# A change to a kernel

A Trainium2 kernel in Tile for eight cores. Each change is traced through the code before it is run; then its result is given, and at the end why.

## The inputs

From the reference program:

~~~python
D_MODEL = 1024
BATCH = 1
SEQ = 1024
DEPTH = 1
MEM_LEN = 256
EPS = 1e-6
NEG_INF = -1e30
CONV_DIM = D_MODEL
CONV_KERNEL = 31
SSD_INNER = 2 * D_MODEL
SSD_HEAD_DIM = 64
SSD_HEADS = SSD_INNER // SSD_HEAD_DIM
SSD_GROUPS = 4
SSD_STATE = 128
SSD_CONV = 4
SSD_CHUNK = 128
SSD_XBC = SSD_INNER + 2 * SSD_GROUPS * SSD_STATE
ATTN_HEADS = 16
ATTN_KV_HEADS = 4
ATTN_HEAD_DIM = 64
ATTN_DIM = ATTN_HEADS * ATTN_HEAD_DIM
ATTN_KV_DIM = ATTN_KV_HEADS * ATTN_HEAD_DIM
ATTN_WINDOW = 128
ATTN_BLOCK = 128
REL_BUCKETS = 32
REL_MAX_DIST = 128
XATTN_HEADS = 4
XATTN_HEAD_DIM = D_MODEL // XATTN_HEADS
N_BRANCH = 3
MLP_HIDDEN = 4 * D_MODEL
OFF_CONV = 0
OFF_Z = OFF_CONV + 2 * CONV_DIM
OFF_XBC = OFF_Z + SSD_INNER
OFF_DT = OFF_XBC + SSD_XBC
OFF_Q = OFF_DT + SSD_HEADS
OFF_K = OFF_Q + ATTN_DIM
OFF_V = OFF_K + ATTN_KV_DIM
OFF_GATE = OFF_V + ATTN_KV_DIM
IN_COLS = OFF_GATE + N_BRANCH * D_MODEL
kernel_name = "hybrid_conv_ssd_swa_gated_trunk"
~~~

The reference program's inputs, by name, type and shape, before any split over the cores:

~~~text
x: bfloat16 [1, 1024, 1024]
mem: bfloat16 [1, 256, 1024]
rel_table: bfloat16 [32, 16]
norm_mix: bfloat16 [1, 1024]
w_in: bfloat16 [1, 1024, 11808]
gate_bias: bfloat16 [1, 3, 1024]
conv_dw_w: bfloat16 [1, 31, 1024]
conv_dw_b: bfloat16 [1, 1024]
conv_ln_g: bfloat16 [1, 1024]
conv_ln_b: bfloat16 [1, 1024]
w_conv_out: bfloat16 [1, 1024, 1024]
ssd_conv_w: bfloat16 [1, 4, 3072]
ssd_conv_b: bfloat16 [1, 3072]
ssd_dt_bias: bfloat16 [1, 32]
ssd_A_log: bfloat16 [1, 32]
ssd_D: bfloat16 [1, 32]
ssd_norm_g: bfloat16 [1, 2048]
w_ssd_out: bfloat16 [1, 2048, 1024]
attn_q_norm: bfloat16 [1, 64]
attn_k_norm: bfloat16 [1, 64]
attn_sinks: bfloat16 [1, 16]
w_attn_out: bfloat16 [1, 1024, 1024]
w_mix_out: bfloat16 [1, 1024, 1024]
norm_xattn: bfloat16 [1, 1024]
norm_mem: bfloat16 [1, 1024]
w_xq: bfloat16 [1, 1024, 1024]
w_xkv: bfloat16 [1, 1024, 2048]
xattn_q_norm: bfloat16 [1, 256]
xattn_k_norm: bfloat16 [1, 256]
w_xo: bfloat16 [1, 1024, 1024]
norm_mlp: bfloat16 [1, 1024]
w_mlp_up: bfloat16 [1, 1024, 4096]
w_mlp_down: bfloat16 [1, 4096, 1024]
~~~

## The kernel

This version passes the check below. Parts that the changes do not touch are left out, as marked.

~~~python
import math
import numpy as np
import concourse.bass as bass
from concourse import mybir
from concourse.kernels.custom_comms.mesh import (
    tile_mesh_allgather_device,
    tile_mesh_alltoall_device,
)
F32 = mybir.dt.float32
F16 = mybir.dt.float16
BF16 = mybir.dt.bfloat16
ACT = mybir.ActivationFunctionType
ALU = mybir.AluOpType
AX = mybir.AxisListType
PSUM = bass.MemoryType.PSUM
GROUPS = [list(range(8))]
EPS = 1e-6
NEG = -1e30
O_Z = 2048
O_XBC = 4096
O_DT = O_XBC + 3072
O_Q = O_DT + 32
O_K = O_Q + 1024
O_V = O_K + 256
O_G = O_V + 256
# ... lines 26 to 51 left out
def kernel(tc, ins, outs):
    nc = tc.nc
    out = outs[0]
    PE, V, S, G, SP = nc.tensor, nc.vector, nc.scalar, nc.gpsimd, nc.sync
    def bcast3(ap2, n):
        return ap2.unsqueeze(2).to_broadcast([ap2.shape[0], ap2.shape[1], n])
    def bmid(ap2, n):
        return ap2.unsqueeze(1).to_broadcast([ap2.shape[0], n, ap2.shape[1]])
# ... lines 60 to 62 left out
    with es:
        es.enter_context(tc.manual_schedule(engines={mybir.EngineType.SP}))
        const = es.enter_context(tc.tile_pool(name="const", bufs=1))
        arena = es.enter_context(tc.tile_pool(name="arena", bufs=1))
        psum = es.enter_context(tc.tile_pool(name="psum", bufs=2, space=PSUM))
        dram = es.enter_context(tc.tile_pool(name="dram", bufs=1, space=bass.MemoryType.DRAM))
        def mm(shape=(128, 512), dt=F32, name="mm"):
            return psum.tile(list(shape), dt, tag="mm", bufs=2, name=name)
        def tr(shape, dt=F16, name="tr"):
            return psum.tile(list(shape), dt, tag="tr", bufs=3, name=name)
        def sm(shape, dt=F32, name="sm"):
            return psum.tile(list(shape), dt, tag="sm", bufs=3, name=name)
        class Reg:
            def __init__(self, start, size):
                self.cur, self.end, self.tags = start, start + size, {}
            def t(self, shape, dt, name, bufs=1):
                if name not in self.tags:
                    nb = int(np.prod(shape[1:])) * mybir.dt.size(dt)
                    nb = (nb + 31) // 32 * 32
                    self.tags[name] = self.cur
                    self.cur += nb * bufs
                    assert self.cur <= self.end, (name, self.cur, self.end)
                return arena.tile(list(shape), dt, name=name, tag=f"{name}_{self.tags[name]}", bufs=bufs,
                                  offset=self.tags[name])
            def sub(self, size):
                r = Reg(self.cur, size)
                self.cur += size
                assert self.cur <= self.end, (self.cur, self.end)
                return r
        KB = 1024
# ... lines 93 to 105 left out
        SYNC, NOSYNC = mybir.DependencyClass.Sync, mybir.DependencyClass.NoSync
        def order(later, first, kind, why):
            tc.add_manual_dep(later.ins, first.ins.name,
                              mybir.DependencyInfo(kind, mybir.DependencyReason.DATA), reason=why)
        big = []
        def big_load(dst, src):
            d = SP.dma_start(out=dst, in_=src)
            if len(big) >= 2:
                order(d, big[-2], SYNC, "few loads in flight")
            big.append(d)
            return d
        def unit(slot, src, kb=8, after=(None, None)):
            w = arena.tile([128, kb, 8192 // kb], BF16, name=f"w{slot}", tag=f"w{slot}", offset=unit_off[slot])
            srck = src.rearrange("(k p) c -> p k c", p=128)
            for h in range(2):
                hk = slice(h * kb // 2, (h + 1) * kb // 2)
                d = big_load(w[:, hk, :], srck[:, hk, :])
                if after[h] is not None:
                    order(d, after[h], SYNC, "the exchange goes first")
            return w
        xown = keep.t([128, 1024], BF16, "xown")
        S.dma_start(out=xown[:], in_=ins["x"][0])
        gmix = early.t([1, 1024], BF16, "gmix")
        S.dma_start(out=gmix[:], in_=ins["norm_mix"][0:1, :])
        warm = const.tile([128, 1], F32, name="warm")
        V.memset(warm[:], 0.0)
        S.activation(warm[:], warm[:], ACT.Exp)
        oneb = const.tile([1, 128], BF16, name="oneb")
        V.memset(oneb[:], 1.0)
        relt = const.tile([33, 2], BF16, name="relt")
# ... lines 136 to 138 left out
        vq = const.tile([2, 2, 64], BF16, name="vq")
# ... lines 140 to 153 left out
        sink = const.tile([128, 2], BF16, name="sink")
        SP.dma_start(out=sink[:], in_=ins["attn_sinks"][0:1, :].partition_broadcast(128))
        sv = const.tile([128, 3, 4], BF16, name="sv")
# ... lines 157 to 159 left out
        id32 = const.tile([128, 128], F32, name="id32")
        V.memset(id32[:], 1.0)
        G.affine_select(out=id32[:], in_=id32[:], pattern=[[-1, 128]], compare_op=ALU.is_equal,
                        fill=0.0, base=0, channel_multiplier=1)
        id16 = const.tile([128, 128], F16, name="id16")
        V.tensor_copy(id16[:], id32[:])
        idb = const.tile([128, 128], BF16, name="idb")
        V.tensor_copy(idb[:], id32[:])
        mhalf = const.tile([128, 32], F32, name="mhalf")
        V.memset(mhalf[:], -0.5)
        def rstd_of(dst, ss, n, eps=EPS, eng=V):
            w = ss.shape[-1]
            eng.tensor_scalar(dst, ss, 1.0 / n, eps, ALU.mult, ALU.add)
            return G.tensor_tensor(out=dst, in0=dst, in1=mhalf[:, 0:w], op=ALU.pow)
        evac_i = [0]
        def evac(dst, src):
            evac_i[0] += 1
            if evac_i[0] % 2:
                return S.copy(dst, src)
            else:
                return V.tensor_copy(dst, src)
        ss_o = keep.t([128, 32], F32, "ss_o")
        rs_o = keep.t([128, 32], F32, "rs_o")
        uTs = [prj.t([128, 8, 512], F16, f"uT{j}") for j in range(2)]
        uTo = prj.t([128, 8, 128], F16, "uTo")
        pows, tps = [], []
        def norm_stat(src, ss, rs, reg, after=None):
            junk = reg.t([128, 1024], F16, "njunk")
            sq_ = S.activation(junk[:], src, ACT.Square, accum_out=ss)
            if after is not None:
                order(sq_, after, NOSYNC, "comes late")
            pows.append(rstd_of(rs, ss, 1024))
        def norm_T(src, g, rs, dst, reg, ev=None, pp=None):
            u = reg.t([128, 1024], F16, "nu")
            for j in range(2):
                js = slice(j * 512, (j + 1) * 512)
                V.scalar_tensor_tensor(u[:, js], src[:, js], rs, g[j], ALU.mult, ALU.mult)
                pt = (pp or tr)([128, 4, 128], F16, name="pt")
                for k in range(4):
                    tps.append(PE.transpose(pt[:, k, :], u[:, (4 * j + k) * 128:(4 * j + k + 1) * 128], id16[:]))
                last = (ev or evac)(dst[:, 4 * j:4 * j + 4, :], pt[:])
            return last
        norm_stat(xown[:], ss_o[:, 0:1], rs_o[:, 0:1], early)
        gps = [sm([128, 512], F32, name="gps") for _ in range(2)]
        for j in range(2):
            PE.matmul(gps[j][:], lhsT=oneb[:], rhs=gmix[:, j * 512:(j + 1) * 512], start=True, stop=True)
        uTo_done = norm_T(xown[:], [g[:] for g in gps], rs_o[:, 0:1], uTo[:], early, ev=V.tensor_copy)
        rv_ps = sm([2, 384], F32, name="rv_ps")
        order(PE.matmul(rv_ps[:], lhsT=relt[:], rhs=onehot[:], start=True, stop=True), tps[7], NOSYNC, "own rows first")
        rv = early.t([2, 384], BF16, "rv")
        S.copy(rv[:], rv_ps[:])
        vq_ps = sm([128, 2], BF16, name="vq_ps")
        order(PE.transpose(vq_ps[:], vq[:].rearrange("p a b -> p (a b)"), idb[0:2, 0:2]), tps[7], NOSYNC,
              "own rows first")
        gq = const.tile([128, 2], F32, name="gq")
        V.tensor_copy(gq[:], vq_ps[:])
        ggk = const.tile([128, 1], F32, name="ggk")
# ... lines 217 to 225 left out
        GATHER, SWAP = "R P F -> S P R F", "R P S F -> S P R F"
        def send(i, dst, src, **kw):
            return i, cc.remote_dma_broadcast_einops(dst, src, remote_sem=cc.sems[i], **kw), dst
        def receive(x):
            cc.wait_inc(cc.sems[x[0]], x[1], acquire=[x[2]])
# ... lines 231 to 234 left out
        def uT_blk(t, k):
            return uTs[k // 4][:, t, (k % 4) * 128:(k % 4 + 1) * 128]
        def uT_half(n, k):
            return uTs[k // 4][:, 4 * n:4 * n + 4, (k % 4) * 128:(k % 4 + 1) * 128]
        rvd = dram.tile([2, 384], BF16, name="rvd")
# ... lines 240 to 246 left out
        vrow = const.tile([128, 128], BF16, name="vrow")
# ... lines 248 to 250 left out
        d = SP.dma_start(out=wch[:, :, 256:512], in_=win[:, :, bass.ds(pid * 256 + O_XBC, 256)])
        order(d, uTo_done, SYNC, "the gather of uT goes first")
        for b in range(2):
            SP.dma_start(out=vrow[32 + 4 * b:36 + 4 * b, :], in_=scw[:, bass.ds(pid * 256 + b * 128, 128)])
# ... lines 255 to 280 left out
        flag = const.tile([128, 2], F32, name="flag")
# ... lines 282 to 284 left out
        vrow2 = const.tile([40, 128], BF16, name="vrow2")
# ... lines 286 to 289 left out
        tri32 = const.tile([128, 128], F32, name="tri32")
        V.memset(tri32[:], 1.0)
        G.affine_select(out=tri32[:], in_=tri32[:], pattern=[[1, 128]], compare_op=ALU.is_ge,
                        fill=0.0, base=0, channel_multiplier=-1)
        nmask = const.tile([128, 128], F32, name="nmask")
        V.tensor_scalar(nmask[:], tri32[:], 1.0, -NEG, ALU.subtract, ALU.mult)
        jm = const.tile([128, 128], BF16, name="jm")
# ... lines 297 to 299 left out
        colz = const.tile([128, 1], F32, name="colz")
        V.memset(colz[:], 1.0)
        V.memset(colz[0:1, :], 0.0)
        lnq = const.tile([128, 1], F32, name="lnq")
        V.memset(lnq[:], math.log(0.25))
        onec = const.tile([128, 1], F32, name="onec")
        V.memset(onec[:], 1.0)
        sv32 = const.tile([128, 3, 4], F32, name="sv32")
        order(V.tensor_copy(sv32[:], sv[:]), uTo_done, NOSYNC, "sv comes late")
        aexp = const.tile([128, 4], F32, name="aexp")
        S.activation(aexp[:], sv32[:, 1, :], ACT.Exp)
# ... lines 311 to 313 left out
        dtr = const.tile([128, 8, 4], F32, name="dtr")
        ssq = const.tile([128, 8, 3], F32, name="ssq")
        rsq = const.tile([128, 8, 3], F32, name="rsq")
# ... lines 317 to 319 left out
        def row_part(t, ks):
            if t not in row_ps:
                row_ps[t] = (mm, sm)[t % 2]((128, 260), name="prow")
            for k in ks:
                m_ = PE.matmul(row_ps[t][:], lhsT=uT_blk(t, k), rhs=wqkd[:, k, :], start=k == 0, stop=k == 7)
            row_mm.append(m_)
        for t in range(4):
            row_part(t, range(4))
        def row(t):
            row_part(t, range(4, 8) if t < 4 else range(8))
            ps = row_ps[t]
            row_ev.append(S.copy(qk[:, t, :], ps[:, 0:192]))
            V.tensor_copy(vv[:, t, :], ps[:, 192:256])
            row_v.append(V.tensor_tensor(out=dtr[:, t, :], in0=ps[:, 256:260], in1=sv32[:, 0, :], op=ALU.add))
            V.tensor_scalar(vz[:, t, :], vv[:, t, :], colz[:], None, ALU.mult)
            sqj = early.t([128, 192], F32, "sqj", bufs=2)
            S.activation(sqj[:], qk[:, t, :], ACT.Square)
            V.tensor_reduce(ssq[:, t, :], sqj[:].rearrange("p (h d) -> p h d", h=3), AX.X, ALU.add)
            if t % 2:
                rstd_of(rsq[:, t - 1:t + 1, :].rearrange("p a b -> p (a b)"),
                        ssq[:, t - 1:t + 1, :].rearrange("p a b -> p (a b)"), 64)
        sendAt = keep.t([128, 8, 128], F16, "sendAt")
        qT = att.t([128, 2, 1024], F16, "qT")
        order(G.memset(qT[:], 0.0), jm_done, NOSYNC, "small ones first")
        kT = att.t([128, 1024], F16, "kT")
        def qk_prep(b):
            qn = early.t([128, 128], F16, "qn", bufs=8)
            G.tensor_tensor(out=qn[:].rearrange("p (h d) -> p h d", h=2),
                            in0=qk[:, b, 0:128].rearrange("p (h d) -> p h d", h=2),
                            in1=bcast3(rsq[:, b, 0:2], 64), op=ALU.mult)
            kn = att.t([128, 128], F16, "kn", bufs=2)
            V.tensor_scalar(kn[:].rearrange("p (h d) -> p h d", h=2), bmid(qk[:, b, 128:192], 2),
                            rsq[:, b, 2:3], None, ALU.mult)
            pq = tr([128, 2, 128], F16, name="pq")
            PE.transpose(pq[:, 0, :], qn[:], id16[:])
            PE.transpose(pq[:, 1, :], kn[:], id16[:])
            V.tensor_copy(qT[0:64, 0, b * 128:(b + 1) * 128], pq[0:64, 0, :])
            V.tensor_copy(qT[64:128, 1, b * 128:(b + 1) * 128], pq[64:128, 0, :])
            V.tensor_scalar(kT[:, b * 128:(b + 1) * 128], pq[:, 1, :], ggk[:], None, ALU.mult)
        last_exp = [None]
        first_exps = []
        def attn_head(b):
            lg = sm([128, 2, 256], F32, name="lg")
            tbx = tb0 if b == 0 else tb
            PE.matmul(lg[:].rearrange("p a b -> p (a b)"), lhsT=jm[:],
                      rhs=tbx[:].rearrange("p a b -> p (a b)"), start=True, stop=True)
            lo = 128 if b == 0 else 1
            for h in range(2):
                PE.matmul(lg[:, h, lo:256], lhsT=qT[:, h, b * 128:(b + 1) * 128],
                          rhs=kT[:, (b - 1) * 128 + lo:(b + 1) * 128],
                          start=False, stop=True, skip_group_check=True)
            nmx = att.t([128, 2], F32, "nmx", bufs=3)
            V.tensor_reduce(nmx[:], lg[:], AX.X, ALU.max, negate=True)
            pr = att.t([128, 2, 256], F16, "pr", bufs=2)
            sums = att.t([128, 2], F32, "sums", bufs=3)
            for h in range(2):
                last_exp[0] = S.activation(pr[:, h, :], lg[:, h, :], ACT.Exp, bias=nmx[:, h:h + 1],
                                           accum_out=sums[:, h:h + 1])
            first_exps.append(last_exp[0])
            return pr, sums
        def attn_tail(b, pr, sums):
            V.reciprocal(sums[:], sums[:])
            pt = tr([128, 4, 128], F16, name="ptp")
            for h in range(2):
                for kb in range(2):
                    PE.transpose(pt[:, h * 2 + kb, :], pr[:, h, kb * 128:(kb + 1) * 128], id16[:])
            pT = att.t([128, 4, 128], F16, "pT", bufs=2)
            evac(pT[:], pt[:])
            o = sm([128, 2, 64], F32, name="o")
            for h in range(2):
                if b > 0:
                    PE.matmul(o[:, h, :], lhsT=pT[:, h * 2, :], rhs=vz[:, b - 1, :], start=True, stop=False)
                PE.matmul(o[:, h, :], lhsT=pT[:, h * 2 + 1, :], rhs=vv[:, b, :], start=b == 0, stop=True)
            on = att.t([128, 128], F16, "on", bufs=2)
            V.tensor_tensor(out=on[:].rearrange("p (h d) -> p h d", h=2), in0=o[:],
                            in1=bcast3(sums[:], 64), op=ALU.mult)
            po = tr([128, 128], F16, name="po")
            PE.transpose(po[:], on[:], id16[:])
            evac(sendAt[:, b, :], po[:])
        kvs = keep.t([128, 2, 256], F16, "kvs")
        NP = (8, 8)
        def memory_kv():
            raws = []
            memT = mem.t([128, 8, 256], F16, "memT")
            for a in range(2):
                norm_T(memr[a][:], [gmem[:, j * 512:(j + 1) * 512] for j in range(2)], rs_o[:, 1 + a:2 + a], memT[:, :, a * 128:(a + 1) * 128], early)
            for a in range(2):
                ps = mm((128, 256), name="pkv")
                for k in range(8):
                    PE.matmul(ps[:], lhsT=memT[:, k, a * 128:(a + 1) * 128], rhs=wkv[:, k, :],
                              start=k == 0, stop=k == 7)
                junk = early.t([128, 1024], F16, "njunk")
                S.activation(junk[:, 0:256], ps[:], ACT.Square, accum_out=ss_o[:, 3 + a:4 + a])
                raw = mem.t([128, 256], F32, f"raw{a}")
                S.copy(raw[:], ps[:])
                raws.append(raw)
            return raws
        def memory_scale(raws):
            rk = rs_o[:, 3:5]
            order(rstd_of(rk, ss_o[:, 3:5], 256, eng=G), xd2s[1], NOSYNC, "the chunks go first")
            G.tensor_scalar(rk, rk, flag[:, 0:1], flag[:, 1:2], ALU.mult, ALU.add)
            for a in range(2):
                order(S.activation(kvs[:, a, :], raws[a][:], ACT.Copy, scale=rs_o[:, 3 + a:4 + a]),
                      xbcs[1], NOSYNC, "the chunks go first")
            xs.append(send(5, kvr[:], kvs[:].rearrange("p a c -> p (a c)"), repeat=GATHER))
        xs = []
        for t in range(4):
            row(t)
        for t in range(4, 8):
            row(t)
        order(V.tensor_copy(tb[:, :, 0], sink[:]), row_v[7], NOSYNC, "rows first")
        tb0 = att.t([128, 2, 256], BF16, "tb0")
        V.tensor_copy(tb0[:], tb[:])
        V.memset(tb0[:, :, 1:128], NEG)
        for a in range(2):
            norm_stat(memr[a][:], ss_o[:, 1 + a:2 + a], rs_o[:, 1 + a:2 + a], early, after=row_ev[7])
        dtf = dtr[:].rearrange("p c h -> p (c h)")
        nab = const.tile([128, 32], F32, name="nab")
        V.scalar_tensor_tensor(nab[:], dtf, -1.0, dtf, ALU.mult, ALU.min)
        S.activation(nab[:], nab[:], ACT.Exp)
        S.activation(nab[:], nab[:], ACT.Ln, bias=onec[:])
        dtv = const.tile([128, 32], F32, name="dtv")
        V.scalar_tensor_tensor(dtv[:], dtf, 0.0, nab[:], ALU.max, ALU.add)
        da = const.tile([128, 32], F32, name="da")
        V.scalar_tensor_tensor(da[:].rearrange("p (c h) -> p c h", c=8),
                               dtv[:].rearrange("p (c h) -> p c h", c=8), -1.0,
                               bmid(aexp[:], 8), ALU.mult, ALU.mult)
        cs_ps = sm([128, 2, 32], F32, name="cs_ps")
        one32 = const.tile([128, 128], F32, name="one32")
        G.memset(one32[:], 1.0)
        PE.matmul(cs_ps[:, 0, :], lhsT=tri32[:], rhs=da[:], start=True, stop=True)
        PE.matmul(cs_ps[:, 1, :], lhsT=one32[:], rhs=da[:], start=True, stop=True)
        cs = const.tile([128, 2, 32], F32, name="cs")
        V.tensor_copy(cs[:], cs_ps[:])
        ncs = const.tile([128, 32], F32, name="ncs")
        V.tensor_scalar(ncs[:], cs[:, 0, :], -1.0, None, ALU.mult)
        csT_ps = sm([32, 128], F32, name="csT_ps")
        PE.transpose(csT_ps[:], cs[:, 0, :], id32[:])
        csT = early.t([32, 128], F32, "csT")
        V.tensor_copy(csT[:], csT_ps[:])
        csd = dram.tile([32, 128], F32, name="csd")
        G.dma_start(out=csd[:], in_=csT[:])
        masks = []
        csb = arena.tile([128, 32, 128], F32, name="csb", tag="csb", offset=unit_off[2])
        for hh in range(2):
            G.dma_start(out=csb[:, hh * 16:(hh + 1) * 16, :].rearrange("p a b -> p (a b)"),
                        in_=csd[hh * 16:(hh + 1) * 16, :].rearrange("a b -> (a b)").unsqueeze(0)
                        .partition_broadcast(128))
        for c in range(8):
            masks.append(G.tensor_tensor(out=csb[:, c * 4:c * 4 + 4, :], in0=csb[:, c * 4:c * 4 + 4, :],
                                         in1=bmid(nmask[:], 4), op=ALU.add))
        ecs = const.tile([128, 32], F32, name="ecs")
        S.activation(ecs[:], cs[:, 0, :], ACT.Exp, bias=lnq[:])
        cdec = const.tile([128, 32], F32, name="cdec")
        S.activation(cdec[:], cs[:, 1, :], ACT.Exp)
        dte = const.tile([128, 32], F32, name="dte")
        V.tensor_tensor(out=dte[:], in0=cs[:, 1, :], in1=cs[:, 0, :], op=ALU.subtract)
        S.activation(dte[:], dte[:], ACT.Exp)
        s1 = const.tile([128, 32], F32, name="s1")
        V.tensor_scalar(s1[:], dtv[:], 1.0 / 32, None, ALU.mult)
        s2 = const.tile([128, 32], F32, name="s2")
        V.tensor_tensor(out=s2[:], in0=s1[:], in1=dte[:], op=ALU.mult)
        pv_ps = sm([128, 64], BF16, name="pv_ps")
        PE.transpose(pv_ps[:], vrow[0:64, :], idb[0:64, 0:64])
        pv = const.tile([128, 64], F32, name="pv")
        V.tensor_copy(pv[:], pv_ps[:])
        pvh = const.tile([128, 31], F32, name="pvh")
        V.tensor_scalar(pvh[:], pv[:, 0:31], 0.5, None, ALU.mult)
        id2 = const.tile([128, 128], BF16, name="id2")
        V.tensor_scalar(id2[:], idb[:], 2.0, None, ALU.mult)
        ones16 = const.tile([128, 1], BF16, name="ones16")
        V.memset(ones16[:], 1.0)
        xgg = const.tile([128, 2], F32, name="xgg")
        V.scalar_tensor_tensor(xgg[:], pv[:, 50:52], 0.0625, pv[:, 52:54], ALU.mult, ALU.mult)
        pg_ps = sm([128, 40], BF16, name="pg_ps")
        PE.transpose(pg_ps[:], vrow2[:], idb[0:40, 0:40])
        pg = const.tile([128, 40], F32, name="pg")
        V.tensor_scalar(pg[:, 0:24], pg_ps[:, 0:24], 0.5, None, ALU.mult)
        V.tensor_scalar(pg[:, 24:32], pg_ps[:, 24:32], 1.0 / 32, None, ALU.mult)
        V.tensor_scalar(pg[:, 32:40], pg_ps[:, 32:40], 1.0 / 16, None, ALU.mult)
        qk_prep(0)
        qk_prep(1)
        heads = [attn_head(0)]
        for b in range(8):
            if b < 6:
                qk_prep(b + 2)
            if b < 7:
                heads.append(attn_head(b + 1))
            attn_tail(b, *heads[b])
        x_at = send(2, recvAt[:], sendAt[:], rearrange=SWAP)
        w_conv = unit(7, ins["w_conv_out"][0])
        def proj_ch(m, n):
            ps = mm(name="pch")
            for k in range(8):
                PE.matmul(ps[:], lhsT=wch[:, k, m * 128:(m + 1) * 128], rhs=uT_half(n, k),
                          start=k == 0, stop=k == 7)
            return ps
        d4 = ssd.t([128, 12, 128], BF16, "d4")
        for m in range(4):
            for k in range(1, 4):
                r = 32 + 4 * m + k
                V.tensor_scalar(d4[:, m * 3 + k - 1, :], idb[:], pv[:, r:r + 1], None, ALU.mult)
        dI = ssd.t([128, 4, 128], F16, "dI")
        for h in range(4):
            V.tensor_scalar(dI[:, h, :], id16[:], sv32[:, 2, h:h + 1], 1.0 / 32, ALU.mult, ALU.mult)
        xbp = ssd.t([128, 4, 3 + 1024], F16, "xbp")
        V.memset(xbp[:, :, 0:3], 0.0)
        xbc = ssd.t([128, 4, 1024], F16, "xbc")
        zs = ssd.t([128, 8, 256], F16, "zs")
        def conv4(m, n):
            t0 = ssd.t([128, 512], F16, "t0", bufs=2) if m % 2 else con.t([128, 512], F16, "hc", bufs=2)
            G.tensor_scalar(t0[:], xbp[:, m, n * 512:n * 512 + 512], pv[:, 32 + 4 * m:33 + 4 * m],
                            pv[:, 56 + m:57 + m], ALU.mult, ALU.add)
            ps = sm((128, 512), name="pc4") if n == 0 and m > 1 else mm(name="pc4")
            for k in range(1, 4):
                PE.matmul(ps[:], lhsT=d4[:, m * 3 + k - 1, :], rhs=xbp[:, m, n * 512 + k:n * 512 + k + 512],
                          start=k == 1, stop=False)
            PE.matmul(ps[:], lhsT=id16[:], rhs=t0[:], start=False, stop=True)
            th = ssd.t([128, 512], F32, "th", bufs=2)
            S.activation(th[:], ps[:], ACT.Tanh, scale=0.5)
            V.scalar_tensor_tensor(xbc[:, m, n * 512:(n + 1) * 512], th[:], 1.0, ps[:],
                                   ALU.add, ALU.mult)
        def proj_z(t):
            ps = mm((128, 256), name="pz")
            for k in range(8):
                PE.matmul(ps[:], lhsT=uT_blk(t, k), rhs=wz[:, k, :], start=k == 0, stop=k == 7)
            th = ssd.t([128, 256], F32, "thz", bufs=2)
            S.activation(th[:], ps[:], ACT.Tanh, scale=0.5)
            V.scalar_tensor_tensor(zs[:, t, :], th[:], 1.0, ps[:], ALU.add, ALU.mult)
        sendB = ssd.t([128, 8, 258], F16, "sendB")
        ssy = ssd.t([128, 8], F32, "ssy")
        half = const.tile([128, 8], F32, name="half")
        G.memset(half[:], 0.5)
        st = ssd.t([128, 256], F32, "st")
        state = [None]
        xd2s = []
        xbcs = []
        def h4(ap):
            return ap.rearrange("p (h d) -> p h d", h=4)
        def ssd_front(c):
            sl = slice(c * 128, (c + 1) * 128)
            c4 = slice(c * 4, c * 4 + 4)
            dc = ssd.t([128, 4, 128], F16, "dc", bufs=2)
            for h in range(4):
                d = S.activation(dc[:, h, :], csb[:, c * 4 + h, :], ACT.Exp, bias=ncs[:, c * 4 + h:c * 4 + h + 1])
                if c < 2:
                    order(d, last_exp[0], NOSYNC, "csb comes late")
            pt = tr([128, 3, 128], F16, name="ptx")
            for i in range(3):
                PE.transpose(pt[:, i, :], xbc[:, i, sl], id16[:])
            xb = ssd.t([128, 384], F16, "xb", bufs=2)
            xbcs.append(S.copy(xb[:], pt[:].rearrange("p a b -> p (a b)")))
            xd = ssd.t([128, 256], F16, "xd", bufs=2)
            V.tensor_tensor(out=h4(xd[:]), in0=h4(xb[:, 0:256]), in1=bcast3(s1[:, c4], 64), op=ALU.mult)
            xd2 = ssd.t([128, 256], F16, "xd2", bufs=2)
            x_ = G.tensor_tensor(out=h4(xd2[:]), in0=h4(xb[:, 0:256]), in1=bcast3(s2[:, c4], 64), op=ALU.mult)
            xd2s.append(x_)
            cb = sm([128, 128], F32, name="cb")
            PE.matmul(cb[:], lhsT=xbc[:, 2, sl], rhs=xbc[:, 3, sl], start=True, stop=True)
            cbm = ssd.t([128, 128], F16, "cbm", bufs=2)
            S.activation(cbm[:], cb[:], ACT.Copy, scale=0.25)
            sc = ssd.t([128, 4, 128], F16, "sc", bufs=2)
            V.tensor_tensor(out=sc[:], in0=dc[:], in1=bmid(cbm[:], 4), op=ALU.mult)
            return xb, xd, xd2, sc
        def ssd_back(c, xb, xd, xd2, sc):
            sl = slice(c * 128, (c + 1) * 128)
            c4 = slice(c * 4, c * 4 + 4)
            before = state[0]
            if c < 7:
                sp_ = sm([128, 256], F32, name="sp_")
                PE.matmul(sp_[:], lhsT=xb[:, 256:384], rhs=xd2[:], start=True, stop=True)
                if c == 0:
                    V.tensor_copy(st[:], sp_[:])
                else:
                    G.tensor_tensor(out=h4(st[:]), in0=h4(st[:]), in1=bcast3(cdec[:, c4], 64), op=ALU.mult)
                    V.tensor_tensor(out=st[:], in0=sp_[:], in1=st[:], op=ALU.add)
                st16 = ssd.t([128, 256], F16, "st16", bufs=2)
                S.copy(st16[:], st[:])
                state[0] = st16
            yp = sm([128, 256], F32, name="yp")
            for h in range(4):
                hs = slice(h * 64, (h + 1) * 64)
                PE.matmul(yp[:, hs], lhsT=sc[:, h, :], rhs=xd[:, hs], start=True, stop=False)
                PE.matmul(yp[:, hs], lhsT=dI[:, h, :], rhs=xb[:, hs], start=False, stop=True)
            yz = ssd.t([128, 256], F16, "yz", bufs=2)
            if c > 0:
                y2 = ssd.t([128, 256], F32, "y2", bufs=1)
                yo = sm([128, 256], F32, name="yo")
                PE.matmul(yo[:], lhsT=xbc[:, 3, sl], rhs=before[:], start=True, stop=True)
                t1 = ssd.t([128, 256], F32, "t1", bufs=1)
                V.tensor_tensor(out=h4(t1[:]), in0=h4(yo[:]), in1=bcast3(ecs[:, c4], 64), op=ALU.mult)
                V.tensor_tensor(out=y2[:], in0=yp[:], in1=t1[:], op=ALU.add)
                ysrc = y2[:]
            else:
                ysrc = yp[:]
            V.scalar_tensor_tensor(yz[:], ysrc, 1.0 / 32, zs[:, c, :], ALU.mult, ALU.mult)
            yj = ssd.t([128, 256], F16, "yj", bufs=1)
            S.activation(yj[:], yz[:], ACT.Square, accum_out=ssy[:, c:c + 1])
            pt2 = tr([128, 2, 128], F16, name="pty")
            for i in range(2):
                PE.transpose(pt2[:, i, :], yz[:, i * 128:(i + 1) * 128], id16[:])
            V.tensor_scalar(sendB[:, c, 0:128], pt2[:, 0, :], pv[:, 54:55], None, ALU.mult)
            S.activation(sendB[:, c, 128:256], pt2[:, 1, :], ACT.Copy, scale=pv[:, 55:56])
        gT = keep.t([128, 24, 128], F16, "gT")
        def blocks_mm(rhs, w, h, base=None, name="pb2"):
            ps = mm((128, 4, 128), name=name)
            for jj in range(4):
                d0 = (4 * h + jj) * 128
                if base is not None:
                    PE.matmul(ps[:, jj, :], lhsT=base[:, d0:d0 + 128], rhs=id2[:], start=True, stop=False)
                n_ = len(rhs)
                for i, b in enumerate(rhs):
                    PE.matmul(ps[:, jj, :], lhsT=w[i // 8][:, i % 8, d0:d0 + 128], rhs=b,
                              start=i == 0 and base is None, stop=i == n_ - 1)
            return ps
        def gate(i, hs=(0, 1)):
            for h in hs:
                ps = blocks_mm([uTo[:, k, :] for k in range(8)], [wg[i]], h, name="pg")
                for jj in range(4):
                    c = i * 8 + 4 * h + jj
                    S.activation(gT[:, c, :], ps[:, jj, :], ACT.Tanh, scale=0.5, bias=pg[:, c:c + 1])
        for n in range(2):
            for m in range(4):
                ps = proj_ch(2 + m, n)
                S.copy(xbp[:, m, 3 + n * 512:3 + (n + 1) * 512], ps[:])
        hpad = Reg(SSD0 + SSD_N - 2112, 2112).t([128, 30 + 1024], F16, "hpad")
        V.memset(hpad[:, 0:30], 0.0)
        for n in range(2):
            ps_a = proj_ch(0, n)
            ps_g = proj_ch(1, n)
            th = ssd.t([128, 512], F32, "th", bufs=2)
            S.activation(th[:], ps_g[:], ACT.Tanh, scale=0.5)
            V.scalar_tensor_tensor(hpad[:, 30 + n * 512:30 + (n + 1) * 512], th[:], 1.0, ps_a[:],
                                   ALU.add, ALU.mult)
        for n in range(2):
            if n == 0:
                gate(0)
                wg.append(unit(0, ins["w_in"][0][:, O_G + 1024:O_G + 2048]))
            else:
                gate(1)
                w_ssd = [unit(0, ins["w_ssd_out"][0][0:1024, :])]
            for m in range(4):
                conv4(m, n)
            if n == 0:
                raws = memory_kv()
                wg.append(unit(1, ins["w_in"][0][:, O_G + 2048:O_G + 3072]))
                w_attn = unit(3, ins["w_attn_out"][0])
            fronts = []
            for c in range(4 * n, 4 * n + 4):
                proj_z(c)
                fronts.append(ssd_front(c))
                if len(fronts) > 1:
                    ssd_back(c - 1, *fronts[-2])
                if c == 1:
                    memory_scale(raws)
            ssd_back(4 * n + 3, *fronts[-1])
        G.tensor_tensor(out=ssy[:], in0=ssy[:], in1=half[:], op=ALU.pow)
        G.tensor_copy(sendB[:, :, 256], ssy[:])
        b_done = G.tensor_tensor(out=sendB[:, :, 257], in0=ssy[:], in1=sendB[:, :, 256], op=ALU.subtract)
        x_b = send(3, recvB[:], sendB[:], rearrange=SWAP)
        assert ssd.cur <= SSD0 + SSD_N - 2112
        sendAc = Reg(keep.tags["sendAt"], 2 * KB).t([128, 8, 128], F16, "sendAc")
        dconv = con.t([128, 31 - NP[0], 128], BF16, "dconv")
        for k in range(NP[0], 31):
            V.tensor_scalar(dconv[:, k - NP[0], :], idb[:], pvh[:, k:k + 1], None, ALU.mult)
        acc = con.t([128, 1024], F32, "acc")
        for n in range(2):
            an = acc[:, n * 512:(n + 1) * 512]
            for k in range(NP[n]):
                hk = hpad[:, n * 512 + k:n * 512 + k + 512]
                if k == 0:
                    V.tensor_scalar(an, hk, pvh[:, 0:1], pv[:, 31:32], ALU.mult, ALU.add)
                else:
                    V.scalar_tensor_tensor(an, hk, pvh[:, k:k + 1], an, ALU.mult, ALU.add)
        hc = con.t([128, 512], F16, "hc", bufs=2)
        for n in range(2):
            ps = (mm, sm)[n]((128, 512), name="pconv")
            for k in range(NP[n], 31):
                PE.matmul(ps[:], lhsT=dconv[:, k - NP[0], :], rhs=hpad[:, n * 512 + k:n * 512 + k + 512],
                          start=k == NP[n], stop=k == 30)
            hcn = hc if n == 0 else con.t([128, 512], F16, "hc", bufs=2)
            V.tensor_tensor(out=hcn[:], in0=ps[:], in1=acc[:, n * 512:(n + 1) * 512], op=ALU.add)
            if n == 1:
                gate(2, (0,))
            pt = mm([128, 4, 128], F16, name="ptc")
            for t in range(4):
                PE.transpose(pt[:, t, :], hcn[:, t * 128:(t + 1) * 128], id16[:])
            ac_done = V.tensor_copy(sendAc[:, 4 * n:4 * n + 4, :], pt[:])
        x_ac = send(4, recvAc[:], sendAc[:], rearrange=SWAP)
        gate(2, (1,))
        w_ssd.append(unit(2, ins["w_ssd_out"][0][1024:2048, :]))
        late = Reg(PRJ0 + 32 * KB, 4 * KB)
        lng = late.t([128, 1024], BF16, "lng")
        lnb = late.t([128, 1024], BF16, "lnb")
        SP.dma_start(out=lng[:], in_=ins["conv_ln_g"][0:1, :].partition_broadcast(128))
        SP.dma_start(out=lnb[:], in_=ins["conv_ln_b"][0:1, :].partition_broadcast(128))
        w_mix = unit(4, ins["w_mix_out"][0])
        for x in (x_at, x_b, x_ac, xs[0]):
            receive(x)
        ccs.close()
        s2r = Reg(SSD0, SSD_N)
        s2r.cur += 32 * KB
        kxT = s2r.t([128, 8, 256], F16, "kxT")
        h2T = s2r.t([128, 8, 128], F32, "h2T")
        h2 = s2r.t([128, 1024], F32, "h2")
        w_xq = unit(5, ins["w_xq"][0], after=(b_done, ac_done))
        w_xo = unit(6, ins["w_xo"][0])
        a2 = Reg(ATT0, ATT_N)
        a2.cur = ATT0 + 18 * KB + 512
        mgT = a2.t([128, 8, 128], F32, "mgT")
        a2.cur = ATT0
        hid = a2.t([128, 32, 128], BF16, "hid")
        px = a2.t([128, 1024], F16, "px")
        c2 = Reg(CON0, CON_N)
        late2 = Reg(PRJ0 + 36928, 2 * KB)
        t8 = Reg(PRJ0 + 32 * KB, 4 * KB)
        def T8():
            return t8.t([128, 8, 128], F16, "T8", bufs=2)
        def tmp():
            return late2.t([128, 4, 128], F32, "tmp")
        def to_T4(src, dst, scale=None):
            pt = tr([128, 4, 128], F16, name="pt2")
            for i in range(4):
                PE.transpose(pt[:, i, :], src[:, i * 128:(i + 1) * 128], id16[:])
            if scale is not None:
                V.tensor_scalar(dst, pt[:], scale, None, ALU.mult)
            else:
                evac(dst, pt[:])
        def gated(dst, ps, i, h):
            return V.scalar_tensor_tensor(dst, gT[:, i * 8 + 4 * h:i * 8 + 4 * h + 4, :], 1.0, ps[:], ALU.add, ALU.mult)
        with tc.high_priority():
            gss = const.tile([128, 4], F32, name="gss")
            rss = const.tile([128, 8], F32, name="rss")
# ... lines 753 to 755 left out
            grs = const.tile([128, 4], F32, name="grs")
            rstd_of(grs[:], gss[:], 512, eps=EPS / 65536)
            dg = Reg(CON0 + 10 * KB, 2 * KB).t([128, 4, 128], F32, "dg")
            for g in range(4):
                dg_done = V.tensor_scalar(dg[:, g, :], id32[:], grs[:, g:g + 1], None, ALU.mult)
            grb = sm([128, 4, 128], F32, name="grb")
            PE.matmul(grb[:], lhsT=one32[:], rhs=dg[:], start=True, stop=True)
            for R in range(8):
# ... lines 764 to 767 left out
            mu = const.tile([128, 1], F32, name="mu")
            cth = c2.t([128, 1024], F32, "cth")
            S.activation(cth[:].rearrange("p (a b) -> p a b", a=8), hrow, ACT.Copy, accum_out=mu[:])
            nmu = const.tile([128, 1], F32, name="nmu")
            S.activation(nmu[:], mu[:], ACT.Copy, scale=-1.0 / 1024)
            ca = c2.t([128, 1024], F32, "ca")
            S.activation(cth[:].rearrange("p (a b) -> p a b", a=8), hrow, ACT.Square, bias=nmu[:],
                         accum_out=ss_o[:, 5:6])
            rstd_of(rs_o[:, 5:6], ss_o[:, 5:6], 1024, eng=G)
            ca_first = V.scalar_tensor_tensor(ca[:].rearrange("p (a b) -> p a b", a=8), hrow, nmu[:],
                                              lng[:].rearrange("p (a b) -> p a b", a=8), ALU.add, ALU.mult)
            order(ca_first, yn_done, NOSYNC, "the group norm goes first")
            ca_second = V.scalar_tensor_tensor(ca[:], ca[:], rs_o[:, 5:6], lnb[:], ALU.mult, ALU.add)
            S.activation(cth[:], ca[:], ACT.Tanh, scale=0.5)
            cs16 = c2.t([128, 1024], F16, "cs16")
            cs_done = V.scalar_tensor_tensor(cs16[:], cth[:], 1.0, ca[:], ALU.add, ALU.mult)
        for h in range(2):
            ps = blocks_mm([recvAt[:, k, :] for k in range(8)], [w_attn], h)
            d = gated(mgT[:, 4 * h:4 * h + 4, :], ps, 2, h)
            order(d, dg_done, NOSYNC, "the group norm goes first")
        order(ca_second, d, NOSYNC, "frees the PSUM")
        for h in range(2):
            ps = blocks_mm([recvB[:, k // 2, (k % 2) * 128:(k % 2 + 1) * 128] for k in range(16)], w_ssd, h)
            t_ = tmp()
            order(gated(t_[:], ps, 1, h), cs_done, NOSYNC, "the layer norm goes first")
            V.tensor_tensor(out=mgT[:, 4 * h:4 * h + 4, :], in0=mgT[:, 4 * h:4 * h + 4, :], in1=t_[:], op=ALU.add)
        caT = c2.t([128, 8, 128], F16, "caT")
        for j in range(2):
            to_T4(cs16[:, j * 512:(j + 1) * 512], caT[:, 4 * j:4 * j + 4, :], scale=0.5)
        mT = T8()
        for h in range(2):
# ... lines 799 to 812 left out
        def colsum(dst, sq, blocks):
            for i, b in enumerate(blocks):
                PE.matmul(dst, lhsT=sq[:, b, :], rhs=ones16[:], start=i == 0, stop=i == len(blocks) - 1)
        def pair_mm(rhs, w, p, base=None):
            ps = (mm, sm)[p % 2]((128, 2, 128), name="pp")
            for jj in range(2):
                d0 = (2 * p + jj) * 128
                if base is not None:
                    PE.matmul(ps[:, jj, :], lhsT=base[:, d0:d0 + 128], rhs=id2[:], start=True, stop=False)
                for k in range(8):
                    PE.matmul(ps[:, jj, :], lhsT=w[:, k, d0:d0 + 128], rhs=rhs[:, k, :],
                              start=k == 0 and base is None, stop=k == 7)
            return ps
        sq1 = c2.t([128, 8, 128], BF16, "sq1")
        hxT = T8()
        h1s = m2.t([128, 2, 8, 128], F16, "h1s")
        id16x = const.tile([128, 128], F16, name="id16x")
        V.tensor_scalar(id16x[:], id16[:], 16.0, None, ALU.mult)
        for p in range(4):
            b = slice(2 * p, 2 * p + 2)
            ps = pair_mm(mT, w_mix, p, base=xown)
            V.tensor_tensor(out=hxT[:, b, :], in0=ps[:], in1=bcast3(pg[:, 24 + 2 * p:26 + 2 * p], 128), op=ALU.mult)
            S.activation(h1s[:, 0, b, :], ps[:], ACT.Copy, scale=1.0 / 32)
            S.activation(sq1[:, b, :], ps[:], ACT.Square, scale=0.5)
            V.scalar_tensor_tensor(h1s[:, 1, b, :], ps[:], 1.0 / 32, h1s[:, 0, b, :], ALU.mult, ALU.subtract)
        sqq = c2.t([128, 8, 128], BF16, "sqq")
# ... lines 839 to 841 left out
        qe = const.tile([128, 1], F32, name="qe")
        rq = const.tile([128, 4], F32, name="rq")
        nm = const.tile([128, 4], F32, name="nm")
        sx = const.tile([128, 4], F32, name="sx")
        def xq_head(hh):
            b = slice(2 * hh, 2 * hh + 2)
            ps = pair_mm(hxT, w_xq, hh)
            V.tensor_copy(qxT[:, b, :], ps[:])
            S.activation(sqq[:, b, :], ps[:], ACT.Square)
        def head_scale(hh):
            h1_ = slice(hh, hh + 1)
            ssp = tr([128, 2], F32, name="ssp")
            if hh == 0:
                colsum(ssp[:, 1:2], sq1, range(8))
                V.tensor_scalar(qe[:], ssp[:, 1:2], EPS / (256.0 * 1024.0), EPS * EPS / 256.0, ALU.mult, ALU.add)
            colsum(ssp[:, 0:1], sqq, (2 * hh, 2 * hh + 1))
            V.tensor_scalar(rq[:, h1_], ssp[:, 0:1], 1.0 / 256, qe[:], ALU.mult, ALU.add)
            G.tensor_tensor(out=rq[:, h1_], in0=rq[:, h1_], in1=mhalf[:, 0:1], op=ALU.pow)
        def softmax_head(hh):
            h1_ = slice(hh, hh + 1)
            lg = sm([128, 256], F32, name="lgx")
            for d in range(2):
                PE.matmul(lg[:], lhsT=qxT[:, hh * 2 + d, :], rhs=kxT[:, hh * 2 + d, :], start=d == 0, stop=d == 1)
            V.tensor_reduce(nm[:, h1_], lg[:], AX.X, ALU.max, negate=True)
            V.tensor_tensor(out=nm[:, h1_], in0=nm[:, h1_], in1=rq[:, h1_], op=ALU.mult)
            pxh = px[:, hh * 256:(hh + 1) * 256]
            S.activation(pxh, lg[:], ACT.Exp, bias=nm[:, h1_], scale=rq[:, h1_], accum_out=sx[:, h1_])
            V.reciprocal(sx[:, h1_], sx[:, h1_])
            V.tensor_scalar(pxh, pxh, sx[:, h1_], None, ALU.mult)
        def out_head(hh):
            b = slice(2 * hh, 2 * hh + 2)
            pt = tr([128, 2, 128], F16, name="ptx2")
            for i in range(2):
                PE.transpose(pt[:, i, :], px[:, hh * 256 + i * 128:hh * 256 + (i + 1) * 128], id16[:])
            S.copy(pxT[:, b, :], pt[:])
            po = tr([128, 2, 128], F32, name="pox")
            for d in range(2):
                for a in range(2):
                    PE.matmul(po[:, d, :], lhsT=kvr[:, 4 + hh, a * 256 + d * 128:a * 256 + (d + 1) * 128],
                              rhs=pxT[:, hh * 2 + a, :], start=a == 0, stop=a == 1)
            V.tensor_copy(oxT[:, b, :], po[:])
# ... lines 883 to 894 left out
        for hh in range(4):
            out_head(hh)
        pxo = [(mm, sm)[p % 2]((128, 2, 128), name="pxo") for p in range(4)]
        def xo_part(p, ks, hl=False):
            for jj in range(2):
                d = 2 * p + jj
                for i in range(2 if hl else 0):
                    PE.matmul(pxo[p][:, jj, :], lhsT=id16x[:], rhs=h1s[:, i, d, :],
                              start=i == 0 and jj == 0, stop=False, skip_group_check=True)
                for k in ks:
                    PE.matmul(pxo[p][:, jj, :], lhsT=w_xo[:, k, d * 128:(d + 1) * 128], rhs=oxT[:, k, :],
                              start=False, stop=k == 7, skip_group_check=True)
# ... lines 907 to 915 left out
        for p in range(4):
# ... lines 917 to 919 left out
            if p % 2 == 0:
                for jj in range(2):
                    j = 2 * p + jj
                    S.activation(umT[:, j, :], ps[:, jj, :], ACT.Copy, scale=pg[:, 32 + j:33 + j])
            else:
                V.tensor_tensor(out=umT[:, b, :], in0=ps[:], in1=bcast3(pg[:, 32 + 2 * p:34 + 2 * p], 128),
                                op=ALU.mult)
# ... lines 927 to 930 left out
        r2v = const.tile([128, 1], F32, name="r2v")
        for j in range(0, 32, 4):
            ps = (tr if j < 12 else mm)((128, 4, 128), F32, name="pup")
            for i in range(4):
                w, cc0 = w_up[(j + i) // 8], ((j + i) % 8) * 128
# ... lines 936 to 940 left out
            V.tensor_tensor(out=hid[:, j:j + 4, :].rearrange("p a b -> p (a b)"), in0=rl[:], in1=rl[:],
                            op=ALU.mult)
        ss2 = sm([128, 1], F32, name="ss2")
        colsum(ss2[:], sq2, range(8))
        V.tensor_scalar(r2v[:], ss2[:], 1.0 / (256.0 * 1024.0), EPS / 256.0, ALU.mult, ALU.add)
# ... lines 946 to 961 left out
        for c0, cn in cols[:3]:
            ogs.append(arena.tile([128, 8, cn], BF16, name=f"og{c0}", tag=f"og{c0}", offset=og_at))
            og_at += 16 * cn
        ogl = arena.tile([128, 8, 256], BF16, name="ogl", tag="ogl", offset=og_at)
        ogs += [ogl[:, :, :128], ogl[:, :, 128:]]
        with tc.collective(replica_groups=GROUPS, shared_outs=[og[:] for og in ogs], sems=len(cols)) as cc:
            for x, (c0, cn) in enumerate(cols):
                csl = slice(c0, c0 + cn)
                n, w0 = c0 // 512, c0 % 512
                pd = mm((128, cn), name="pdn")
                for k in range(32):
                    PE.matmul(pd[:], lhsT=hid[:, k, :], rhs=w_dn[2 * n + k // 16][:, k % 16, w0:w0 + cn],
# ... lines 974 to 982 left out
~~~

## The check

Each version is built for the chip and then run in the instruction-level simulator with its race detector on. The run must end, and the outputs must be finite and agree with the reference within bounds. A version can fail by a data race, a semaphore race, a deadlock, NaN or inf, wrong values, a read of memory that it has not written, or a refusal by the build. The simulator fills memory that was never written with NaN and refuses most reads of bytes that still belong to an earlier tile. Tile gives a tile its slot at its first write; tiles of one tag take their slots in the order in which the code first writes them, while other ready work may be reordered; a deadlock over slots is found when the kernel is built.

## Change 1, to the kernel above

~~~diff
--- before.py
+++ after.py
@@ -397,7 +397,7 @@
             PE.transpose(po[:], on[:], id16[:])
             evac(sendAt[:, b, :], po[:])
         kvs = keep.t([128, 2, 256], F16, "kvs")
-        NP = (8, 8)
+        NP = (8, 14)
         def memory_kv():
             raws = []
             memT = mem.t([128, 8, 256], F16, "memT")
@@ -530,7 +530,7 @@
             t0 = ssd.t([128, 512], F16, "t0", bufs=2) if m % 2 else con.t([128, 512], F16, "hc", bufs=2)
             G.tensor_scalar(t0[:], xbp[:, m, n * 512:n * 512 + 512], pv[:, 32 + 4 * m:33 + 4 * m],
                             pv[:, 56 + m:57 + m], ALU.mult, ALU.add)
-            ps = sm((128, 512), name="pc4") if n == 0 and m > 1 else mm(name="pc4")
+            ps = sm((128, 512), name="pc4") if m > 1 else mm(name="pc4")
             for k in range(1, 4):
                 PE.matmul(ps[:], lhsT=d4[:, m * 3 + k - 1, :], rhs=xbp[:, m, n * 512 + k:n * 512 + k + 512],
                           start=k == 1, stop=False)
@@ -619,7 +619,7 @@
             for i in range(2):
                 PE.transpose(pt2[:, i, :], yz[:, i * 128:(i + 1) * 128], id16[:])
             V.tensor_scalar(sendB[:, c, 0:128], pt2[:, 0, :], pv[:, 54:55], None, ALU.mult)
-            S.activation(sendB[:, c, 128:256], pt2[:, 1, :], ACT.Copy, scale=pv[:, 55:56])
+            G.tensor_scalar(sendB[:, c, 128:256], pt2[:, 1, :], pv[:, 55:56], None, ALU.mult)
         gT = keep.t([128, 24, 128], F16, "gT")
         def blocks_mm(rhs, w, h, base=None, name="pb2"):
             ps = mm((128, 4, 128), name=name)
~~~

### Trace

1. The hunks in order.
   - Hunk 1: `NP = (8, 8)` becomes `(8, 14)`. It touches the tap split of the 31-tap convolution for n = 1: the `acc` loop on the Vector engine and the matmul loop over `dconv`.
   - Hunk 2: `pc4` takes tag "sm" for m > 1 in both halves n, where before it did so only for n = 0. It touches PSUM tags "mm" (2 slots) and "sm" (3 slots).
   - Hunk 3: the evacuation of `pt2[:, 1, :]` into `sendB[:, c, 128:256]` moves from `S.activation` to `G.tensor_scalar`. It touches a "tr" PSUM tile, `pv[:, 55:56]` and `sendB`.

2. Hunk 1, does the split still cover each tap once? For n = 0 the Vector loop runs k = 0..7 and the matmuls run k = 8..30, as before. For n = 1 the Vector loop runs k = 0..13 and the matmuls run `range(14, 31)`. Tap 0 starts with `pvh[:, 0:1]` and the bias `pv[:, 31:32]`; taps 1, 7 and 13 add `pvh[:, k:k+1]` times `hpad`. Together that is 14 + 17 = 31 taps.

3. Hunk 1, is `dconv` indexed rightly? It has shape `[128, 31 - NP[0], 128]`, so 23 blocks, filled for k = 8..30 at block k − 8. The n = 1 matmuls read `dconv[:, k - NP[0], :]`: k = 14 reads block 6, k = 20 block 12, k = 30 block 22. All are written, and each holds its own tap. Blocks 0..5 are still read by n = 0.

4. Hunk 1, flags and bounds. `start=k == NP[n]` is true at k = 14 for n = 1, and `stop=k == 30` closes the group, so the bank is begun afresh. The new Vector read at k = 13, n = 1 covers `hpad` columns 525 to 1036, inside 1054. Those columns come from the `hpad` writes at 30..541 and 542..1053, which precede it. `acc` keeps its size and is added by `V.tensor_tensor` after all its taps.

5. Hunk 2, size and slots. `sm((128, 512), name="pc4")` in float32 is 2048 bytes, one bank; the tag already holds such tiles, for example `gps`. In n = 1 the first writes run m = 0 and 1 on "mm", then m = 2 and 3 on "sm".

6. Hunk 2, could the order of "sm" slots close a cycle? Before n = 1, the last "sm" users are `cb`, `sp_`, `yp` and `yo` of chunks 2 and 3. `ssd_back(3, ...)` is issued before `gate(1)` and before the n = 1 `conv4` calls. The readers that release those tiles need `st`, `ecs` and n = 0 `xbc` columns, none of which comes from n = 1's `conv4`. The m = 2 tile is freed by its own Tanh and `V.scalar_tensor_tensor`; they need only `th`, with bufs=2. Then m = 3 takes a slot, and chunk 4's `cb` follows both. No later tile is needed by an earlier release, so the dependency runs one way.

7. Hunk 2, what about "mm" losing two users? After m = 0 and 1 the next are `proj_z(4)`'s `pz`, whose readers are the Tanh and the `zs` write. Fewer claims on that tag add no wait.

8. Hunk 3, which memory does the new operand lie in? `pt2 = tr([128, 2, 128], F16, name="pty")`, and `tr` is `psum.tile(...)` from the pool opened with `space=PSUM`. So `pt2[:, 1, :]` is a PSUM operand. The old line read it on ScalarE, which may read PSUM. `G` is `nc.gpsimd`, by `PE, V, S, G, SP = nc.tensor, nc.vector, nc.scalar, nc.gpsimd, nc.sync`.

9. Is GpSimd allowed to read it? The Trainium skill's page "PSUM — Partial Sum Buffer" gives GpSimd neither read nor write, and says any GpSimd operation with a PSUM operand fails the back end's verifier with "GPSIMD Instructions cannot access PSUM". The engine is named explicitly, so no engine choice can move the instruction elsewhere. The other Gpsimd compute instructions printed keep to SBUF, for example `xb`, `st`, `ssy`, `csb`, `qk`, `xbp`. The new line alone crosses the boundary, and it is reached for every c from 0 to 7.

10. Arithmetic and ordering in hunk 3. `pv[:, 55:56]` is a float32 SBUF column, `pv` has 64 columns, and `pt2` times that scalar is what the Copy with scale gave. `sendB[:, c, 128:256]` is followed by GpSimd writes to columns 256 and 257, which do not overlap. Values would agree; legality is what fails.

11. Weighing: hunks 1 and 2 hold on the printed lines. Hunk 3 places a PSUM source on an engine with no path to PSUM, which is certain on every schedule and precedes any run. The forecast is a refusal by the build at `G.tensor_scalar(sendB[:, c, 128:256], pt2[:, 1, :], ...)`.

Verdict before the run: the build refuses it (chance of passing: 2 in 100).

### Result

The version was refused by the build.

~~~text
ValueError: I-1213 (InstTensorScalarPtr): ins[0], tensor 'pty_1209', is in PSUM, which the Pool engine (nc.gpsimd) cannot read or write, and the compiler refuses it. Issue this instruction on nc.vector or nc.scalar, or give it a tensor in SBUF
~~~

## Trying a fix

Steps 8 and 9 found this fault: the message's 'pty_1209' is the `pt2` tile that `tr` takes from the PSUM pool, ins[0] of the new `G.tensor_scalar`, and Pool is `nc.gpsimd`. The repair must read it on Vector or Scalar; Vector keeps the evacuation off ScalarE, as the change wanted.

~~~diff
--- before.py
+++ after.py
@@ -620,5 +620,5 @@
                 PE.transpose(pt2[:, i, :], yz[:, i * 128:(i + 1) * 128], id16[:])
             V.tensor_scalar(sendB[:, c, 0:128], pt2[:, 0, :], pv[:, 54:55], None, ALU.mult)
-            G.tensor_scalar(sendB[:, c, 128:256], pt2[:, 1, :], pv[:, 55:56], None, ALU.mult)
+            V.tensor_scalar(sendB[:, c, 128:256], pt2[:, 1, :], pv[:, 55:56], None, ALU.mult)
         gT = keep.t([128, 24, 128], F16, "gT")
         def blocks_mm(rhs, w, h, base=None, name="pb2"):
~~~

VectorE may read PSUM, and the line above already evacuates `pt2[:, 0, :]` in the same form, so the refusal goes and the values stay. Two risks remain: the refusal came before any slot or race check, so the "sm" claims of `pc4` in n = 1 are untried, as is `NP = (8, 14)`. Steps 2 to 7 found both sound on the printed lines, which leaves a modest risk. Chance of passing: 90 in 100.

The patched version passed the check.

The run confirms the cause and cures the fault: the patched version passed the check, though it was not run on a chip. It also shows that hunks 1 and 2 pass together with the mended line; neither was tested alone. Given up is the place on GpSimd: the two evacuations of `pt2` now both stand in the Vector queue. ScalarE, the engine before the change, is the other place to mend.

## Why change 1 failed

The deciding rule stands in the message and in the Trainium skill's page "PSUM — Partial Sum Buffer": GpSimd neither reads nor writes PSUM, whichever tile it is. Before the change both evacuations of `pt2` were on engines that may read PSUM, `V.tensor_scalar` for the first half and `S.activation` for the second. Their outputs, in `sendB`, and their scalars, in `pv`, lie in SBUF, so only the source operand decides the choice of engine.

On a chip. The build refuses this version, so no program exists and nothing reaches a chip.

The trace in hindsight. Steps 8 and 9 decided it, and both hold. Step 9 says "The new line alone crosses the boundary"; among the printed compute instructions on `G` this holds, and for the left-out lines the patched version, which differs only in this line and was built, bears it out. Step 6 names `sp_` and `yo` among the last "sm" users of "chunks 2 and 3"; `ssd_back(3, ...)` does write both. Recounting 14 + 17 = 31 taps, 23 blocks, columns 525 to 1036 and 2048 bytes finds no error. The refusal alone left the taps and the "sm" slots open; the patched version keeps `NP = (8, 14)` and the new tag choice of `pc4` and passed, which bears out steps 2 to 7 for the two hunks together.

To carry over. When an evacuation is moved to another engine, look up the pool that each operand's tile comes from: an instruction written on `nc.gpsimd` may not take a PSUM tile as input or output.
